# A change to a kernel

A Trainium2 kernel in raw Bass. Each change is traced through the code before it is run; then its result is given, and at the end why.

## The inputs

From the reference program:

~~~python
D_MODEL = 1024
BATCH = 1
SEQ = 256
DEPTH = 2
GRID_W = 64
CTX_LEN = 256
N_MOD = 9
RMS_EPS = 1e-6
GN_EPS = 1e-6
D_FF = 2816
NA_HEADS = 8
NA_HEAD_DIM = 64
NA_WIDTH = NA_HEADS * NA_HEAD_DIM
WIN_R = 8
WIN_C = 16
HY_WIDTH = D_MODEL - NA_WIDTH
HY_BANDS = 8
HY_EMB = 1 + 2 * HY_BANDS
HY_ORDER = 64
HY_TARGET = 1e-2
HY_FAST_PCT = 0.3
HY_SLOW_PCT = 1.5
EVEN_IN = 3 * NA_WIDTH + 3 * HY_WIDTH
EVEN_CAT = NA_WIDTH + HY_WIDTH
RET_HEADS = 4
RET_KEY_DIM = D_MODEL // RET_HEADS
RET_VAL_DIM = 2 * RET_KEY_DIM
RET_QK = RET_HEADS * RET_KEY_DIM
RET_V = RET_HEADS * RET_VAL_DIM
RET_IN = 2 * RET_QK + 2 * RET_V
RET_CHUNK = 128
ROPE_BASE = 10000.0
DEPTH_2 = 1
HEAD_DIM = 64
MIX_WIDTH = D_MODEL
N_HEADS = MIX_WIDTH // HEAD_DIM
N_HEADS_B = N_HEADS // 4
N_HEADS_A = N_HEADS - N_HEADS_B
WIDTH_A = N_HEADS_A * HEAD_DIM
WIDTH_B = N_HEADS_B * HEAD_DIM
DILATED_PATTERNS = ((128, 1), (512, 4), (2048, 16))
DIL_BLOCK = 128
MOBA_BLOCK = 256
MOBA_TOPK = 3
MOBA_QCHUNK = 64
def setup_inputs(seed=0):
    out = dict(first_inputs(seed))
    for name, value in second_inputs(seed + 1).items():
        if name != "x":
            out[name + "_2"] = value
    return out
def setup_inputs(seed=0):
    import zlib
    import numpy as np
    out = dict(_drawn_inputs(seed))
    spreads = {}
    factors = {'na_q_gain': 8.0,
     'na_k_gain': 8.0,
     'na_rpb': 8.0,
     'hy_conv_b': 8.0,
     'hy_fb1': 6.974,
     'hy_fb2': 6.078,
     'hy_fb3': 5.008,
     'hy_freq': 8.0,
     'g_out_b_2': 3.424,
     'g_cross_2': 8.0,
     'g_mem_2': 8.0,
     'g_ffn2_2': 3.884}
    for name, (base, spread) in spreads.items():
        noise = np.random.default_rng([zlib.crc32(name.encode()), seed]).standard_normal(out[name].shape)
        drawn = base * np.exp(spread * noise) if base else spread * noise
        out[name] = jnp.asarray(drawn.astype(out[name].dtype))
    for name, factor in factors.items():
        out[name] = (out[name] * factor).astype(out[name].dtype)
    return out
~~~

## The kernel

This version passes the check below. Parts that the changes do not touch are left out, as marked.

~~~python
import math
from contextlib import ExitStack
import numpy as np
import concourse.bass as bass
from concourse import mybir
ACT = mybir.ActivationFunctionType
ALU = mybir.AluOpType
AXX = mybir.AxisListType.X
F32 = mybir.dt.float32
F16 = mybir.dt.float16
P = 128
D = 1024
DC = D // P
SEQ = 256
# ... lines 15 to 27 left out
RET_HEADS = 4
KC_MAX = FC // 2
W_SCALE = 64.0
def shape_constants():
# ... lines 32 to 62 left out
    inv = np.stack([icos, isin], 0).reshape(2, 2, P, SEQ).transpose(2, 0, 1, 3)
# ... lines 64 to 91 left out
    return {n: np.ascontiguousarray(a, dtype=f) for n, a in dict(
        k_mats=mats, k_head_spread=head_spread, k_fwd=fwd, k_inv=inv, k_emb=emb.T, k_window=window, k_na_mask=na_mask,
        k_onehot=onehot, k_rel_mask=rel_mask, k_rope=rope, k_ret=ret).items()}
def program(nc, io, out):
    ctx = ExitStack()
    with ctx:
# ... lines 98 to 114 left out
        lg = sb("lg", [P, 2 * RET_HEADS])
        lgt = sb("lgt", [P, 8, 2 * RET_HEADS])
        inv = sb("inv", [P, SEQ])
# ... lines 118 to 126 left out
        PS = ctx.enter_context(nc.psum_tensor("PS", [P, 8, 512], F32))
# ... lines 128 to 192 left out
        lo_ready = sem("lo_ready")
        block_used = sem("block_used")
        units_drained = sem("units_drained")
# ... lines 196 to 226 left out
        rm_ready, rc_ready, rq_ready, rv_ready, ri_ready, rr_ready, rn_ready = (
            sem(n) for n in ("rm_ready", "rc_ready", "rq_ready", "rv_ready", "ri_ready", "rr_ready", "rn_ready"))
# ... lines 229 to 257 left out
        GEMMS = []
        def gemm(name, kind, w, kc, blocks, T, cols, rhs, parts=1, tok=False, dest=None, scale=1.0, gate=None, ffn=None, need=(), need_2=None, norm=None):
            g = dict(name=name, kind=kind, w=w, kc=kc, blocks=blocks, T=T, cols=cols, rhs=rhs, parts=parts, tok=tok,
                     dest=dest, scale=scale, gate=gate, ffn=ffn, units=blocks // parts, need=list(need), need_2=need_2, norm=norm, mods=0, m0=0, packed=name == "ret_g", late=None, N=T)
# ... lines 262 to 303 left out
        G["gr"] = gemm("ret_g", "store", w["ret_in"][0][:, 4096:], DC, 8, SEQ, 256, x_rhs, dest=gr)
# ... lines 305 to 336 left out
        def drained(g):
            return g["u0"] + g["units"]
# ... lines 339 to 375 left out
        def drained_chunk(g):
            return lambda c: (early_added, g["r"] + 1) if c == DC - 2 else (units_drained, g["u0"] + c // 2 + 1)
# ... lines 378 to 381 left out
        def gain_norm(name, wait, src=X, h=XH, l=XL, sq=SQ):
# ... lines 383 to 390 left out
        SUM_BANKS = [(2, 3)] * (RET_HEADS - 1) + [(5, 4)]
# ... lines 392 to 404 left out
        def _(sp):
# ... lines 406 to 425 left out
            for g in GEMMS:
                wv = g["w"].rearrange("(c p) n -> p c n", p=P)
                def pair(i, slot_free, g=g, wv=wv):
                    for k in range(2):
                        for t in range(2):
# ... lines 431 to 433 left out
                            elif g["cols"] == 256:
# ... lines 435 to 478 left out
                elif isinstance(g["cols"], list):
                    for i in range(n):
                        pair(i, split_before(i))
                elif begin < n:
# ... lines 483 to 486 left out
        def _(pe):
# ... lines 488 to 523 left out
            def pe_gemm(g, between={}):
# ... lines 525 to 531 left out
                def one(k, kp, pair, w, u, first=False, early=False):
                    if kp == 0 and not (isinstance(u, int) and u < 2):
                        pe.wait_ge(units_drained, u - 1)
# ... lines 535 to 547 left out
                    elif first and g["name"] == "mix_out":
# ... lines 549 to 553 left out
                    elif first and g["name"] == "even_out":
# ... lines 555 to 561 left out
                    elif first and g["norm"] is not None:
# ... lines 563 to 580 left out
                def turn_of(i, mods, first=False):
                    for b in range(2 * g["parts"]):
# ... lines 583 to 587 left out
                        elif mods:
# ... lines 589 to 617 left out
            def pe_kv(n):
# ... lines 619 to 621 left out
                if q == 0:
                    pe.wait_ge(units_drained, G["kc"]["u0"] + max(j - 1, 0))
# ... lines 624 to 643 left out
            def pe_attend(span, values_stored, fill=None):
                lo, hi = span
                for u in range(lo, hi + 3):
# ... lines 647 to 661 left out
                    if lo <= v < hi:
                        pe.wait_ge(probs_ready, v + 1)
                        if v == lo:
                            pe.wait_ge(units_drained, values_stored)
# ... lines 666 to 715 left out
            def filter_step(n):
# ... lines 717 to 725 left out
                elif n == 3:
# ... lines 727 to 739 left out
            gi = {g["name"]: g for g in GEMMS}
            pe_gemm(gi["ffn_0a_in"])
            pe_gemm(gi["ffn_0a_out"], {b: lambda b=b: filter_step(b) for b in range(5)} | {7: lambda: pe.wait_ge(filt_ready, 5)})
            pe_gemm(gi["even_u"])
            pe_gemm(gi["even_qk"])
# ... lines 745 to 758 left out
            pe_gemm(gi["even_v"], {0: turn_z})
# ... lines 760 to 762 left out
                ins = mm(PS[32 * (t % 4):32 * (t % 4) + 32, 4, :], head_sum[t], qk_square[:, t, :], start=(t < 4), stop=(t >= 4),
                         skip_group_check=True)
            ins.then_inc(qk_ms, 1)
            pe.wait_ge(dft_back, 32)
            pe.wait_ge(units_drained, drained(gi["even_v"]))
            spectrum(0)
            pe.wait_ge(qk_root, 1)
            pe.wait_ge(heads_back, 16)
            for half in range(2):
                for t in range(4 * half, 4 * half + 4):
                    if t >= 4:
                        pe.wait_ge(qk_ready, t - 3)
                    mm(PS[:, 1 + t % 4, :], head_spread[:, t, :], head_root[:, :], start=True, stop=True).then_inc(qk_rstd, 1)
                spectrum(1, range(2 * half, 2 * half + 2))
            pe.wait_ge(qk_ready, 8)
            pe.wait_ge(spec_copied, 8)
            def na_score(u):
                part, hp, tiles = NA_UNITS[u]
                if u >= 2:
                    pe.wait_ge(na_probs, NA_EXPS[u - 1])
                for qt in tiles:
                    for h in range(2):
                        rows, k0, q0 = slice(64 * h, 64 * h + 64), SEQ * part, SEQ * part + P * qt
                        ins = mm(PS[:, 4 + 2 * (u % 2) + h, k0 * qt:k0 * qt + BOTH - k0], na_q[rows, hp, q0:q0 + P], qk1[rows, 4 + hp, k0:BOTH],
                                 start=True, stop=True, skip_group_check=True)
                ins.then_inc(na_scores, 1)
            def na_turn(u):
                part, hp, tiles = NA_UNITS[u]
                for h in range(2):
                    pe.wait_ge(na_normed, 2 * u + h + 1)
                    if u >= 1:
                        pe.wait_ge(na_copied, 2 * (u - 1) + h + 1)
                    for i in range(4):
                        at = i if part == 0 else 2 * (i % 2) + i // 2
                        ins = turn(PS[:, 2 + h, P * at:P * at + P], na_p[:, 2 * (u % 2) + h, P * i:P * i + P], eye)
                    ins.then_inc(na_turned, 1)
            def na_values(u):
                part, hp, tiles = NA_UNITS[u]
                e, n = hp + 4 * part, P * len(tiles)
                pe.wait_ge(na_copied, 2 * u + 2)
                if e >= 2:
                    if e < 6:
                        pe.wait_ge(na_low, e - 1)
                    else:
                        pe.wait_ge(ot_lo, e - 5)
                for i in range(BOTH // n):
                    for h in range(2):
                        at = 64 * (2 * hp + h)
                        ins = mm(PS[64 * h:64 * h + 64, e % 2, P * tiles[0]:P * tiles[0] + n], V1[:, 2 * part + i, at:at + 64],
                                 probsT[:, h, n * i:n * i + n], start=(i == 0), stop=(i == BOTH // n - 1), skip_group_check=True)
                ins.then_inc(ot_turned if part else na_out, 1)
            pe.wait_ge(units_drained, drained(gi["even_v"]))
            for u in range(len(NA_UNITS) + 3):
                if u < len(NA_UNITS):
                    na_score(u)
                if u >= 3:
                    na_values(u - 3)
                if 2 <= u < len(NA_UNITS) + 2:
                    na_turn(u - 2)
            pe.wait_ge(y_ready, 4)
            pe.wait_ge(ot_lo, 4)
            for c in range(4):
                if c >= 2:
                    pe.wait_ge(hy_out, c - 1)
                for s in range(2):
                    for n in range(4):
                        ins = mm(PS[:, 2 + c % 2, SEQ * s:SEQ * s + SEQ], hy_spec[s][n][:, P * c:P * c + P], idft[:, n, :],
                                 start=(n == 0), stop=(n == 3), skip_group_check=True)
                ins.then_inc(inv_mm, 1)
            pe_gemm(gi["even_out"])
            pe_gemm(gi["ffn_0b_in"])
            pe_gemm(gi["ffn_0b_out"])
            pe_gemm(gi["ffn_1a_in"])
            pe_gemm(gi["ffn_1a_out"])
            pe_gemm(gi["ret_q"])
            pe_gemm(gi["ret_k"])
            def rotary(t):
                if t in (0, 8):
                    pe.wait_ge(units_drained, drained(gi["ret_q"] if t < 8 else gi["ret_k"]))
                if t >= 2:
# ... lines 843 to 849 stand in the diff
                        pe.wait_ge(rp_ready, n - 1)
                    for c in range(2):
# ... lines 852 to 857 stand in the diff
                for e in range(4):
                    for t in range(4):
                        ins = mm(PS[:, 6 + e // 2, SEQ * (e % 2):SEQ * (e % 2) + SEQ], Vr[:, t, 512 * h + P * e:512 * h + P * e + P],
                                 ret_p[:, 4 * (h % 2) + t, :], start=(t == 0), stop=(t == 3), skip_group_check=True)
                    ins.then_inc(ry_ready, 1)
            def ret_sum(h):
                for e in range(4):
                    pe.wait_ge(ryc_ready, 4 * h + e + 1)
                    ins = mm(PS[:, SUM_BANKS[h][0], 0:SEQ], ones, ret_y[:, 4 * (h % 2) + e, :], start=(e == 0), stop=(e == 3))
                ins.then_inc(rm_ready, 1)
            def ret_squares(h):
                for e in range(4):
# ... lines 870 to 882 stand in the diff
            rotary_pair(0)
# ... lines 884 to 891 stand in the diff
            pe_gemm(gi["ffn_2a_in"])
            pe_gemm(gi["ffn_2a_out"])
            pe_gemm(gi["mix_q"])
            pe.wait_ge(mem_loaded, 16 * 4)
            for c in range(DC):
                if c >= 2:
                    pe.wait_ge(mem_ready, c - 1)
                for t in range(2):
                    ins = turn(PS[:, 6 + c % 2, P * t:P * t + P], mem_tok[:, t, P * c:P * c + P], eye)
                ins.then_inc(mem_turned, 1)
            pe.wait_ge(rstd_held, LATE_AT[7] + 1)
            for t in range(2):
                ins = turn(PS[:, BANK_N + 1, P * t:P * t + P], RR[:, P * t:P * t + P], eye)
            ins.then_inc(rstd_turned, 1)
            pe_gemm(gi["mix_k"])
            pe_sums(MEM_NORM, range(DC))
            pe_gemm(gi["mix_v"], {0: lambda: pe_spread(MEM_NORM)})
            pe.wait_ge(units_drained, drained(gi["mix_k"]))
            pe.wait_ge(h_ready, HH0[MEM_NORM + 1])
            pe.wait_ge(xl_ready, H0[MEM_NORM + 1])
            def rel_sum(p):
                group = p // PAIRS_A
                pe.wait_ge(rel_held, p + 1)
                if p == PAIRS_A:
                    pe.wait_ge(rel_probs, 4 * PAIRS)
                ins = mm(PS[:, SUMS[group], 0:SEQ], ones, rel_sq[:, p % 2, :], start=(p in (0, PAIRS_A)),
                         stop=(p in (PAIRS_A - 1, PAIRS - 1)), skip_group_check=True)
                ins.then_inc(rel_summed, 1)
            done = 0
            for p in range(PAIRS + 1):
                if p < PAIRS:
                    if p:
                        pe.wait_ge(rel_probs, 4 * p)
                    for qt in range(2):
                        nk = P * (qt + 1)
                        for h in range(2):
                            rows = slice(64 * h, 64 * h + 64)
                            ins = mm(PS[:, 4 + h, P * qt:P * qt + nk], qk2[rows, p, P * qt:P * qt + P], qk2[rows, 8 + p, 0:nk],
                                     start=True, stop=True, skip_group_check=True)
                    ins.then_inc(rel_scores, 1)
                if p >= 2:
                    rel_sum(p - 2)
                for _ in range(2 if p < PAIRS else 0):
                    pe_kv(done)
                    done += 1
                if p >= 1:
                    if p == 1:
                        pe.wait_ge(units_drained, drained(gi["mix_v"]))
                    for h in range(2):
                        pe.wait_ge(rel_normed, 2 * (p - 1) + h + 1)
                        if p >= 2:
                            pe.wait_ge(rel_copied, 2 * (p - 2) + h + 1)
                        for i in range(3):
                            ins = turn(PS[:, 2 + h, P * i:P * i + P], rel_p[:, 2 * ((p - 1) % 2) + h, P * i:P * i + P], eye)
                        ins.then_inc(rel_turned, 1)
                for _ in range(2 if p < PAIRS - 1 else 1):
                    pe_kv(done)
                    done += 1
                if p >= 1:
                    pe.wait_ge(rel_copied, 2 * (p - 1) + 2)
                    if p >= 2:
                        pe.wait_ge(rel_held, p - 1)
                    for i in range(2):
                        for h in range(2):
                            at = 64 * (2 * (p - 1) + h)
                            ins = mm(PS[64 * h:64 * h + 64, 0, P * i:SEQ], V2[:, i, at:at + 64], rel_pT[:, h, SEQ * i:SEQ * i + SEQ - P * i],
                                     start=(i == 0), stop=(i == 1), skip_group_check=True)
                    ins.then_inc(rel_out, 1)
            rel_sum(PAIRS - 1)
            pe_gemm(gi["mix_out"])
            pe_gemm(gi["cross_q"])
            pe.wait_ge(units_drained, drained(gi["cross_q"]))
            pe_attend(CROSS, drained(gi["cross_q"]))
            pe.wait_ge(out_done, CROSS[1])
            pe_turn_out(O2, 2, range(8), 12)
            pe_gemm(gi["cross_out"])
            pe_gemm(gi["ffn_2b_in"])
            pe_gemm(gi["ffn_2b_out"])
            for c in range(DC):
                pe.wait_ge(h_ready, HH0[11] + c + 1)
# ... lines 972 to 976 left out
        def _(act):
# ... lines 978 to 1012 left out
            def act_gemm(g, after, between={}):
                n, T, u0 = g["blocks"] // 2, g["T"], g["u0"]
                def silu(i, k):
                    if g["late"] is not None:
                        bias = shift_out[:, k, 0:1] if g["N"] > T else 0.0
                        act.wait_ge(units_drained, u0 + k + 1 + 2 * i)
# ... lines 1019 to 1022 left out
                def hidden(i, k):
                    if g["late"] is not None:
                        act.wait_ge(hidden_ready, FC * LATE_FFNS.index(g["name"]) + k + 1 + 2 * i)
                    else:
                        act.wait_ge(units_drained, u0 + k + 1 + 2 * i)
# ... lines 1028 to 1104 left out
            def act_root(n):
                T = NORMS[n]["T"]
                act.wait_ge(inv_ready, n + 1)
                act.activation(root[:, 0:T // 4], inv[:, 0:T // 4], ACT.Sqrt, scale=float(D)).then_inc(root_ready, 1)
# ... lines 1109 to 1168 left out
            def filter_step(n):
# ... lines 1170 to 1172 left out
                elif n == 4:
# ... lines 1174 to 1184 left out
            def convolve(n):
                tile, dst = conv_tile(n)
                if n == 0:
                    act.wait_ge(units_drained, drained(G["u1"]))
# ... lines 1189 to 1201 left out
            def qk_squares():
                act.wait_ge(units_drained, drained(G["qk1"]))
# ... lines 1204 to 1209 left out
                    act.wait_ge(spec_mm, 4 * s + n + 1)
                    copy(hy_spec[s][n], PS[:, (5, 6, 7, 0)[n], :]).then_inc(spec_copied, 1)
                    if s == 0 and n == 1:
                        act.wait_ge(qk_inv, 1)
                        act.activation(head_root[:, :], head_inv[:, :], ACT.Sqrt).then_inc(qk_root, 1)
                        act.activation(warm[:, 0:1], mats[:, 1, 0:1], ACT.Exp)
            def na_exps(u):
                part, hp, tiles = NA_UNITS[u]
                act.wait_ge(na_max, u + 1)
                n = BOTH // len(tiles)
                for h in range(2):
                    for j in range(len(tiles)):
                        at = na_at + NA_EXPS[u] + h * len(tiles) + j
                        act.activation(na_p[:, 2 * (u % 2) + h, n * j:n * j + n], PS[:, 4 + 2 * (u % 2) + h, n * j:n * j + n], ACT.Exp,
                                       bias=stats[:, 0, at:at + 1], accum_out=stats[:, 1, at:at + 1]).then_inc(na_probs, 1)
            def na_copies(u):
                for h in range(2):
                    act.wait_ge(na_turned, 2 * u + h + 1)
                    if u >= 1:
                        act.wait_ge(*((na_out, u) if u <= NA_LAT else (ot_turned, u - NA_LAT)))
                    copy(probsT[:, h, :], PS[:, 2 + h, :]).then_inc(na_copied, 1)
            def na_hold(u):
                part, hp, tiles = NA_UNITS[u]
                if tiles[-1] == 1:
                    act.wait_ge(*((ot_turned, u - NA_LAT + 1) if part else (na_out, u + 1)))
                    back = PS[:, (hp + 4 * part) % 2, 0:SEQ].rearrange("p (q n) -> p q n", q=2)[:, :, ::-1]
                    copy(XH[:, hp, SEQ * part:SEQ * part + SEQ].rearrange("p (q n) -> p q n", q=2), back).then_inc(ot_hi if part else na_held, 1)
            for u in range(len(NA_UNITS) + 3):
                if u >= 3:
                    na_hold(u - 3)
                if 2 <= u < len(NA_UNITS) + 2:
                    na_copies(u - 2)
                if u < len(NA_UNITS):
                    na_exps(u)
            for c in range(4):
                act.wait_ge(hy_out, c + 1)
                copy(XH[:, 4 + c, :], hy_z[:, c, :]).then_inc(hy_hi, 1)
            run("even_out")
            run("ffn_0b_in")
            act.wait_ge(rel_vec, 1)
            act.dma_start(rel_dram, relvec[:, :]).then_inc(rel_stored, 16)
            run("ffn_0b_out", between={3: lg_step})
            run("ffn_1a_in")
            def decays(h):
                if h == 0:
                    act.wait_ge(ret_loaded, 32)
                    act.wait_ge(lg_ready, 1)
                else:
                    act.wait_ge(dec_ready, h)
                for n, (d, m) in enumerate(((h, 0), (RET_HEADS + h, 0), (h, 3), (RET_HEADS + h, 4))):
                    act.activation(ret_e[:, n, :], ret_k[:, m, :], ACT.Exp, scale=lg[:, d:d + 1]).then_inc(dec_exp, 1)
            run("ffn_1a_out", between={b: lambda h=b - 2: decays(h) for b in range(2, 2 + RET_HEADS)})
            run("ret_q")
            run("ret_k")
            run("ret_v")
            def gate(b):
                act.wait_ge(block_used, G["gr"]["w0"] + b + 1)
                act.activation(gr[:, 2 * b:2 * b + 2, :], PS[:, b % 2, :].rearrange("p (t n) -> p t n", t=2), ACT.Silu,
                               scale=1.0 / W_SCALE).then_inc(units_drained, 1)
            def outputs(h):
                if h == 0:
                    act.wait_ge(dec_ready, RET_HEADS)
                if h >= 2:
                    act.wait_ge(zl_ready, 4 * (h - 1))
                for e in range(4):
                    act.wait_ge(ry_ready, 4 * h + 2 * (e // 2) + 2)
                    copy(ret_y[:, 4 * (h % 2) + e, :], PS[:, 6 + e // 2, SEQ * (e % 2):SEQ * (e % 2) + SEQ]).then_inc(ryc_ready, 1)
            def ret_square(h):
                if h == 0:
                    act.wait_ge(rope_ready, 16)
                else:
                    act.wait_ge(rv_ready, h)
                for e in range(4):
                    act.wait_ge(rc_ready, 4 * h + e + 1)
                    act.activation(ret_sq[:, e, :], ret_y[:, 4 * (h % 2) + e, :], ACT.Square).then_inc(rq_ready, 1)
            def ret_root(h):
                act.wait_ge(ri_ready, h + 1)
                act.activation(root[:, :], inv[:, :], ACT.Sqrt).then_inc(rr_ready, 1)
            def gated(h):
                for e in range(4):
# ... lines 1290 to 1304 stand in the diff
            run("ret_out")
            run("ffn_1b_in")
            run("ffn_1b_out")
            run("ffn_2a_in")
            run("ffn_2a_out")
            run("mix_q")
            act.activation(warm[:, 1:2], mats[:, 1, 0:1], ACT.Sqrt)
            for c in range(DC):
                act.wait_ge(mem_turned, c + 1)
                copy(memX[:, c, :], PS[:, 6 + c % 2, 0:SEQ]).then_inc(mem_ready, 1)
            squares(MEM_NORM, range(DC))
            run("mix_k")
            act_root(MEM_NORM)
            run("mix_v", between={1: lambda: act_apply(MEM_NORM)})
            def kv_split(j):
                g, b = kv_next(j)
                split(g, b // 2, b % 2)
            def hold(p):
                act.wait_ge(rel_out, p + 1)
                if p >= 2:
                    act.wait_ge(rel_summed, p - 1)
                back = PS[:, 0, 0:SEQ].rearrange("p (q n) -> p q n", q=2)[:, :, ::-1]
                copy(rel_o[:, p, :].rearrange("p (q n) -> p q n", q=2), back)
                act.activation(rel_sq[:, p % 2, :].rearrange("p (q n) -> p q n", q=2), back, ACT.Square).then_inc(rel_held, 1)
            def copies(p):
                for h in range(2):
                    act.wait_ge(rel_turned, 2 * p + h + 1)
                    if p >= 1:
                        act.wait_ge(rel_out, p)
                    copy(rel_pT[:, h, :], PS[:, 2 + h, 0:3 * P]).then_inc(rel_copied, 1)
            def root_of(group):
                act.wait_ge(rel_inverse, group + 1)
                act.activation(rel_root[:, group, :], rel_inv[:, group, :], ACT.Sqrt).then_inc(rel_rooted, 1)
            for p in range(PAIRS):
                if p >= 2:
                    hold(p - 2)
                if p >= 1:
                    kv_split(p + 1)
                for h in range(2):
                    for qt in range(2):
                        act.wait_ge(rel_max, 2 * p + 2)
                        keys, n = slice(P * qt, P * qt + P * (qt + 1)), rel_at + 4 * p + 2 * h + qt
                        act.activation(rel_p[:, 2 * (p % 2) + h, keys], PS[:, 4 + h, keys], ACT.Exp, bias=stats[:, 0, n:n + 1],
                                       accum_out=stats[:, 1, n:n + 1]).then_inc(rel_probs, 1)
                if p >= 1:
                    copies(p - 1)
            hold(PAIRS - 2)
            act.activation(warm[:, 1:2], mats[:, 1, 0:1], ACT.Sqrt)
            root_of(0)
            copies(PAIRS - 1)
            for c in range(3):
                act.wait_ge(rel_scaled, c + 1)
                copy(XH[:, c, 0:SEQ], rel_o[:, c, :]).then_inc(ot_hi, 1)
                if c == 0:
                    hold(PAIRS - 1)
            for c in range(3, PAIRS_A):
                act.wait_ge(rel_pooled, c - 2)
                copy(XH[:, c, 0:SEQ], rel_o[:, c, :], col("g_out_a_2", c)).then_inc(ot_hi, 1)
            kv_split(PAIRS + 1)
            root_of(1)
            for c in range(PAIRS_A, PAIRS):
                act.wait_ge(rel_scaled, c - 2)
                copy(XH[:, c, 0:SEQ], rel_o[:, c, :]).then_inc(ot_hi, 1)
            run("mix_out")
            run("cross_q")
            act_attend(CROSS)
            act_turn_out(range(8), SEQ, 4)
            run("cross_out")
            run("ffn_2b_in")
            run("ffn_2b_out")
            for n in range(4):
                act.wait_ge(fin_turned, n + 1)
                copy(out_tok[:, n % 2, 512 * (n // 2):512 * (n // 2) + 512], PS[:, n, :]).then_inc(fin_copied, 1)
                if n >= 2:
                    act.wait_ge(fin_copied, n + 1)
                    act.dma_start(out[0, P * (n - 2):P * (n - 2) + P, :], out_tok[:, n - 2, :]).then_inc(stored, 16)
        @block.vector
        def _(dve):
            links = [0]
            def link(ins):
# ... lines 1385 to 1388 left out
            def inverse(dst, sums, n, done):
                link(ts(dst, sums, 1.0 / n, EPS, ALU.mult, ALU.add))
                dve.reciprocal(dst, dst).then_inc(done, 1)
# ... lines 1392 to 1433 left out
            def begin_mods(g):
# ... lines 1435 to 1440 left out
                elif g["mods"]:
                    for k in range(2):
                        mod_split(g["m0"], 0, k)
            def dve_gemm(g, after, between={}):
                n, T, u0, w0 = g["blocks"] // 2, g["T"], g["u0"], g["w0"]
                def product(i, k):
                    dve.wait_ge(silu_done, FC * g["ffn"] + k + 1 + 2 * i)
                    stt(ffn_g[:, k, 0:T], PS[:, 2 * k + 1, 0:T], 1.0 / W_SCALE, ffn_s[:, k, 0:T], ALU.mult, ALU.mult)\
                        .then_inc(units_drained, 1)
                def late_drain(i, k):
# ... lines 1451 to 1454 left out
                    stt(ffn_s[:, k, T:2 * T], PS[:, 2 * k, 0:T], 1.0 / W_SCALE, RR[:, :], ALU.mult, ALU.mult).then_inc(units_drained, 1)
# ... lines 1456 to 1463 left out
                def store(i, k):
                    dve.wait_ge(block_used, w0 + k + 1 + 2 * i)
                    if g["late"] is not None:
# ... lines 1467 to 1477 left out
                        ins.then_inc(units_drained, 1)
# ... lines 1479 to 1484 left out
                    ts(dst, src, g["scale"] / W_SCALE, None, ALU.mult).then_inc(units_drained, 1)
# ... lines 1486 to 1515 left out
                elif g["kind"] == "ffn":
# ... lines 1517 to 1548 left out
            def dve_resid(g, after, between={}):
# ... lines 1550 to 1558 left out
                for b in range(2, nb + 1):
                    while u < 3 and g["done"][u] <= b - 2:
                        dve.wait_ge(block_used, g["w0"] + g["done"][u] + 1)
                        add(u).then_inc(units_drained, 1)
# ... lines 1563 to 1581 left out
                add(3, (1,)).then_inc(units_drained, 1)
# ... lines 1583 to 1588 left out
            def dve_inverse(n):
                q = NORMS[n]["T"] // 4
                dve.wait_ge(ms_ready, n + 1)
                dve.reciprocal(inv[:, 0:q], PS[:, BANK_N, 0:q]).then_inc(inv_ready, 1)
# ... lines 1593 to 1660 left out
            def filter_step(n):
# ... lines 1662 to 1674 left out
                elif n == 3:
# ... lines 1676 to 1726 left out
            inverse(head_inv[:, :], PS[:, 4, :], 64, qk_inv)
# ... lines 1728 to 1732 left out
                    to, qk, root_t = (a.rearrange("p (q n) -> p q n", q=4) for a in (to, qk, root_t))
                    to = to[:, :, ::-1]
                stt(to, qk, gain, root_t, ALU.mult, ALU.mult).then_inc(qk_ready, 1)
            def na_weigh(u):
                part, hp, tiles = NA_UNITS[u]
                n, w = BOTH // len(tiles), len(tiles)
                for h in range(2):
                    at = na_at + NA_EXPS[u] + h * w
                    dve.wait_ge(na_probs, NA_EXPS[u] + (h + 1) * w)
                    link(dve.reciprocal(stats[:, 2, at:at + w], stats[:, 1, at:at + w]))
                    for j in range(w):
                        part_p = na_p[:, 2 * (u % 2) + h, n * j:n * j + n]
                        ins = ts(part_p, part_p, stats[:, 2, at + j:at + j + 1], None, ALU.mult)
                    ins.then_inc(na_normed, 1)
            def na_rest(u):
                part, hp, tiles = NA_UNITS[u]
                if tiles[-1] == 1:
                    dve.wait_ge(*((ot_hi, hp + 1) if part else (na_held, hp + 1)))
                    xl, xh = (a[:, hp, SEQ * part:SEQ * part + SEQ].rearrange("p (q n) -> p q n", q=2) for a in (XL, XH))
                    back = PS[:, (hp + 4 * part) % 2, 0:SEQ].rearrange("p (q n) -> p q n", q=2)[:, :, ::-1]
                    tt(xl, back, xh, ALU.subtract).then_inc(ot_lo if part else na_low, 1)
            dve.wait_ge(nab_ready, 16)
            for u in range(len(NA_UNITS) + 3):
                if u < len(NA_UNITS):
                    part, hp, tiles = NA_UNITS[u]
                    dve.wait_ge(na_scores, u + 1)
                    banks = slice(4 + 2 * (u % 2), 6 + 2 * (u % 2))
                    if part == 0:
                        first = 4 * hp + tiles[0]
                        link(tt(PS[:, banks, 0:SEQ], PS[:, banks, 0:SEQ], na_bias[:, first:first + 3:2, :], ALU.add))
                    at = na_at + NA_EXPS[u]
                    scores = PS[:, banks, :].rearrange("p h (j n) -> p h j n", j=len(tiles))
                    dve.tensor_reduce(stats[:, 0, at:at + 2 * len(tiles)].rearrange("p (h j) -> p h j", h=2), scores, AXX, ALU.max,
                                      negate=True).then_inc(na_max, 1)
                if 1 <= u < len(NA_UNITS) + 1:
                    na_weigh(u - 1)
                if u >= 3:
                    na_rest(u - 3)
            for c in range(5):
                if c < 4:
                    dve.wait_ge(inv_mm, c + 1)
                    link(stt(hy_tmp[:, c % 2, :], hy_z[:, c, :], col("hy_bias", c), PS[:, 2 + c % 2, :], ALU.mult, ALU.add))
                    tt(hy_z[:, c, :], hy_tmp[:, c % 2, :], hy_x0[:, c, :], ALU.mult).then_inc(hy_out, 1)
                if c >= 1:
                    dve.wait_ge(hy_hi, c)
                    tt(XL[:, 3 + c, :], hy_z[:, c - 1, :], XH[:, 3 + c, :], ALU.subtract).then_inc(hy_lo, 1)
            run("even_out")
            run("ffn_0b_in")
            mod_finish(32, 54, [(1, 0)], [(0, 8), (1, 2)], [])
            run("ffn_0b_out", between={3: lg_step})
            run("ffn_1a_in")
            mod_finish(54, MOD_BLOCKS, [(1, 1), (1, 2)], [(1, 8)], [(1, 5)])
            run("ffn_1a_out")
            run("ret_q")
            run("ret_k")
            def rotary(t):
                x = qr[:, t, :] if t < 8 else kr[:, t - 8, 0:SEQ]
                dve.wait_ge(rope_mm, t + 1)
                link(tt(rope_t[:, 2 + t % 2, :], PS[:, 4 + t % 2, 0:SEQ], rope[:, 2 * (t % 2) + 1, :], ALU.mult))
                dve.wait_ge(rope_cos, t + 1)
                tt(x, rope_t[:, t % 2, :], rope_t[:, 2 + t % 2, :], ALU.add).then_inc(rope_ready, 1)
            def decayed(h):
                for t in range(4):
                    dve.wait_ge(rs_ready, 4 * h + t + 1)
                    stt(ret_p[:, 4 * (h % 2) + t, :], PS[:, 4 + t % 2, 0:SEQ], 0.0625, decay[:, 4 * h + t, :], ALU.mult, ALU.mult)\
                        .then_inc(rp_ready, 1)
            def centre(h):
                dve.wait_ge(rm_ready, h + 1)
                for e in range(4):
                    y = ret_y[:, 4 * (h % 2) + e, :]
                    stt(y, PS[:, SUM_BANKS[h][0], 0:SEQ], -1.0 / 512, y, ALU.mult, ALU.add).then_inc(rc_ready, 1)
            def gated(h):
                dve.wait_ge(units_drained, G["gr"]["u0"] + 2 * h + 2)
                for e in range(5):
                    if e < 4:
                        y = ret_y[:, 4 * (h % 2) + e, :]
                        dve.wait_ge(rn_ready, 4 * h + e + 1)
                        tt(y, y, gr[:, 4 * h + e, :], ALU.mult).then_inc(rz_ready, 1)
                    if e >= 1:
                        n = 4 * h + e - 1
# ... lines 1813 to 1827 stand in the diff
            rotary_pair(0)
            run("ret_v", between={b: lambda b=b: rotary_pair(b + 1) for b in range(7)})
            dve.wait_ge(dec_ready, RET_HEADS)
            decayed(0)
            run("ret_g", between={b: lambda b=b: head_step(b) for b in range(8)})
            gated(RET_HEADS - 1)
            at = (N_MOD + 6) * DC
            shift, shift_hi, shift_lo = modT[:, at:at + DC, 0:1], XH[:, :, SEQ:SEQ + 1], XL[:, :, SEQ:SEQ + 1]
            link(dve.tensor_copy(shift_hi, shift))
            tt(shift_lo, shift, shift_hi, ALU.subtract)
            run("ret_out")
            run("ffn_1b_in")
            run("ffn_1b_out")
            run("ffn_2a_in")
            run("ffn_2a_out")
            run("mix_q")
            run("mix_k")
            dve.wait_ge(rstd_turned, 1)
            link(dve.tensor_copy(rstd_col[:, :], PS[:, BANK_N + 1, 0:SEQ].rearrange("p (t n) -> p t n", t=2)[:, :, 0]))
            dve_inverse(MEM_NORM)
            run("mix_v", between={1: lambda: dve_apply(MEM_NORM)})
            def kv_store(j):
                g, b = KV[j]
                src, dst = kv_stored(j)
                dve.wait_ge(block_used, g["w0"] + b + 1)
                ts(dst, src, 1.0 / W_SCALE, None, ALU.mult).then_inc(units_drained, 1)
            def kv_split(j):
                g, b = kv_next(j)
                split(g, b // 2, b % 2)
            def group_inverse(group):
                dve.wait_ge(rel_summed, (PAIRS_A, PAIRS)[group])
                inverse(rel_inv[:, group, :], PS[:, SUMS[group], 0:SEQ], (768, 256)[group], rel_inverse)
            def scaled(c):
                group = c // PAIRS_A
                dve.wait_ge(rel_rooted, group + 1)
                stt(rel_o[:, c, :], rel_o[:, c, :], col("g_out_a_2", c), rel_root[:, group, :], ALU.mult, ALU.mult).then_inc(rel_scaled, 1)
            def low(c):
                dve.wait_ge(ot_hi, 4 + c + 1)
                if 3 <= c < PAIRS_A:
                    ins = stt(XL[:, c, 0:SEQ], rel_o[:, c, :], col("g_out_a_2", c), XH[:, c, 0:SEQ], ALU.mult, ALU.subtract)
                else:
                    ins = tt(XL[:, c, 0:SEQ], rel_o[:, c, :], XH[:, c, 0:SEQ], ALU.subtract)
                ins.then_inc(ot_lo, 1)
            dve.wait_ge(rel_back, 16 * 16)
            for p in range(PAIRS):
                dve.wait_ge(rel_scores, p + 1)
                link(tt(PS[:, 4:6, 0:3 * P], PS[:, 4:6, 0:3 * P], rel_bias[:, 2 * p:2 * p + 2, :], ALU.add))
                for qt in range(2):
                    n = rel_at + 4 * p + qt
                    dve.tensor_reduce(stats[:, 0, n:n + 3:2], PS[:, 4:6, P * qt:P * qt + P * (qt + 1)], AXX, ALU.max,
                                      negate=True).then_inc(rel_max, 1)
                if p >= 1:
                    kv_store(p - 1)
                    kv_split(p + 1)
                for h in range(2):
                    n = rel_at + 4 * p + 2 * h
                    dve.wait_ge(rel_probs, 4 * p + 2 * h + 2)
                    link(dve.reciprocal(stats[:, 2, n:n + 2], stats[:, 1, n:n + 2]))
                    for qt in range(2):
                        part = rel_p[:, 2 * (p % 2) + h, P * qt:P * qt + P * (qt + 1)]
                        ins = ts(part, part, stats[:, 2, n + qt:n + qt + 1], None, ALU.mult)
                    ins.then_inc(rel_normed, 1)
            group_inverse(0)
            scaled(0)
            scaled(1)
            low(0)
            scaled(2)
            for c in range(1, 4):
                low(c)
            group_inverse(1)
            low(4)
            low(5)
            kv_store(PAIRS - 1)
            scaled(6)
            scaled(7)
            low(6)
            low(7)
            kv_split(PAIRS + 1)
            run("mix_out")
            run("cross_q")
# ... lines 1908 to 1913 left out
        def _(pool):
# ... lines 1915 to 1926 left out
            for n, name in enumerate(("ret_logit_f", "ret_logit_b")):
                src = bass.AP(tensor=io[name].tensor, offset=0, ap=[[0, P], [1, RET_HEADS]])
                pool.dma_start(lg[:, RET_HEADS * n:RET_HEADS * n + RET_HEADS], src).then_inc(lg_loaded, 16)
# ... lines 1930 to 1987 left out
            for h in range(RET_HEADS):
# ... lines 1989 to 1996 left out
            for t in range(16):
                x = qr[:, t, :] if t < 8 else kr[:, t - 8, 0:SEQ]
                pool.wait_ge(units_drained, drained(G["qr"] if t < 8 else G["kr"]))
# ... lines 2000 to 2002 left out
            for h in range(RET_HEADS):
# ... lines 2004 to 2039 left out
~~~

## The check

Each version is built for the chip and then run in the instruction-level simulator with its race detector on. The run must end, and the outputs must be finite and agree with the reference within bounds. A version can fail by a data race, a semaphore race, a deadlock, NaN or inf, wrong values, a read of memory that it has not written, or a refusal by the build. The simulator fills memory that was never written with NaN and refuses most reads of bytes that still belong to an earlier tile. The race detector takes semaphore waits and drains, with what follows from them, as order. Queue order serves between TensorE's matmuls and transposes, except in the row-tile case below; on another engine it does not order a compute instruction's write after an earlier compute instruction's read, whatever the distance. It also counts as data races, when nothing orders them, two engines on one PSUM bank and 32-partition quadrant, reads included; two matmuls from different row tiles of one tiling mode into one bank and quadrant; and two Pool instructions in which different Q7 cores both read or both write the same 16 partitions, the cores being counted from each operand's start partition. A wait on an engine's compute instruction covers its earlier compute instructions. Most reads of SBUF or PSUM bytes last written under another tensor's name are refused, padding included.

## Change 1, to the kernel above

~~~diff
--- before.py
+++ after.py
@@ -843,7 +843,7 @@
                     pe.wait_ge(rope_ready, t - 1)
                 src = qr[:, t, :] if t < 8 else kr[:, t - 8, 0:SEQ]
                 mm(PS[:, 4 + t % 2, 0:SEQ], rot, src, start=True, stop=True).then_inc(rope_mm, 1)
-            def retain(h):
+            def ret_scores(h):
                 for t in range(4):
                     n = 4 * h + t
                     if n >= 2:
@@ -852,6 +852,7 @@
                         ins = mm(PS[:, 4 + t % 2, 0:SEQ], kr[:, 2 * h + c, P * t:P * t + P], qr[:, 2 * h + c, :],
                                  start=(c == 0), stop=(c == 1))
                     ins.then_inc(rs_ready, 1)
+            def ret_values(h):
                 pe.wait_ge(rp_ready, 4 * h + 4)
                 if h:
                     pe.wait_ge(ryc_ready, 4 * h)
@@ -870,13 +871,17 @@
                     pe.wait_ge(rq_ready, 4 * h + e + 1)
                     ins = mm(PS[:, SUM_BANKS[h][1], 0:SEQ], ones, ret_sq[:, e, :], start=(e == 0), stop=(e == 3))
                 ins.then_inc(rv_ready, 1)
-            def head_step(h):
-                if h:
-                    ret_sum(h - 1)
-                if h < RET_HEADS:
-                    retain(h)
-                if h:
-                    ret_squares(h - 1)
+            def head_step(b):
+                h = b // 2
+                if b % 2 == 0 and h + 1 < RET_HEADS:
+                    ret_scores(h + 1)
+                    ret_sum(h)
+                    ret_values(h + 1)
+                    ret_squares(h)
+                if b == 2 * RET_HEADS - 3:
+                    ret_sum(RET_HEADS - 1)
+                if b == 2 * RET_HEADS - 2:
+                    ret_squares(RET_HEADS - 1)
             def rotary_pair(b):
                 rotary(2 * b)
                 rotary(2 * b + 1)
@@ -884,8 +889,9 @@
             pe_gemm(gi["ret_v"], {b: lambda b=b: rotary_pair(b + 1) for b in range(7)})
             pe.wait_ge(rope_ready, 16)
             pe.wait_ge(units_drained, drained(gi["ret_v"]))
-            head_step(0)
-            pe_gemm(gi["ret_g"], {2 * h + 1: lambda h=h: head_step(h + 1) for h in range(RET_HEADS)})
+            ret_scores(0)
+            ret_values(0)
+            pe_gemm(gi["ret_g"], {b: lambda b=b: head_step(b) for b in range(7)})
             pe_gemm(gi["ret_out"])
             pe_gemm(gi["ffn_1b_in"])
             pe_gemm(gi["ffn_1b_out"])
@@ -1290,15 +1296,18 @@
                     act.wait_ge(rz_ready, 4 * h + e + 1)
                     copy(ZH[4 * h + e], ret_y[:, 4 * (h % 2) + e, :]).then_inc(zh_ready, 1)
             def head_step(b):
+                h = b // 2
                 gate(b)
-                if b % 2:
-                    h = b // 2 + 1
-                    ret_square(h - 1)
-                    if h < RET_HEADS:
-                        outputs(h)
-                    ret_root(h - 1)
-                elif b:
-                    gated(b // 2 - 1)
+                if b % 2 == 0 and h + 1 < RET_HEADS:
+                    ret_square(h)
+                    outputs(h + 1)
+                    ret_root(h)
+                elif b % 2 and h + 1 < RET_HEADS:
+                    gated(h)
+                if b == 2 * RET_HEADS - 3:
+                    ret_square(RET_HEADS - 1)
+                if b == 2 * RET_HEADS - 2:
+                    ret_root(RET_HEADS - 1)
             outputs(0)
             run("ret_g", between={b: lambda b=b: head_step(b) for b in range(8)})
             gated(RET_HEADS - 1)
@@ -1813,15 +1822,17 @@
                         dve.wait_ge(zh_ready, n + 1)
                         tt(ZL[n], ret_y[:, 4 * (h % 2) + e - 1, :], ZH[n], ALU.subtract).then_inc(zl_ready, 1)
             def head_step(b):
-                if b % 2:
-                    h = b // 2 + 1
-                    centre(h - 1)
-                    if h < RET_HEADS:
-                        decayed(h)
-                    dve.wait_ge(rv_ready, h)
-                    inverse(inv[:, :], PS[:, SUM_BANKS[h - 1][1], 0:SEQ], 512, ri_ready)
-                elif b:
-                    gated(b // 2 - 1)
+                h = b // 2
+                if b % 2 == 0:
+                    if h + 1 < RET_HEADS:
+                        decayed(h + 1)
+                        centre(h)
+                    dve.wait_ge(rv_ready, h + 1)
+                    inverse(inv[:, :], PS[:, SUM_BANKS[h][1], 0:SEQ], 512, ri_ready)
+                elif h + 1 < RET_HEADS:
+                    gated(h)
+                if b == 2 * RET_HEADS - 3:
+                    centre(RET_HEADS - 1)
             def rotary_pair(b):
                 rotary(2 * b)
                 rotary(2 * b + 1)
~~~

### Trace

1. The diff, in order.
 - PE `retain(h)` becomes `ret_scores(h)` (banks 4 and 5, `rs_ready`, waits on `rp_ready`) and `ret_values(h)` (banks 6 and 7, `ret_p`, `Vr`, `ry_ready`, waits on `rp_ready` and `ryc_ready`).
 - PE `head_step(b)` runs scores(h+1), sum(h), values(h+1), squares(h) at b=0,2,4, then sum(3) at b=5 and squares(3) at b=6.
 - The PE prologue is `ret_scores(0)`, `ret_values(0)`; the `ret_g` hooks move from 1,3,5,7 to 0..6.
 - ACT `head_step`: `ret_square`, `outputs`, `ret_root` move to even b and `gated` to odd b; the tail is `ret_square(3)` at 5 and `ret_root(3)` at 6.
 - DVE `head_step`: `decayed(h+1)`, `centre(h)`, inverse(h) at even b, `gated(h)` at 1,3,5, `centre(3)` at 5, inverse(3) at 6.

2. The unrolled queues.
 - PE: S0 V0 | b0: S1 sum0 V1 sq0 | b2: S2 sum1 V2 sq1 | b4: S3 sum2 V3 sq2 | b5: sum3 | b6: sq3.
 - ACT: out0 | b0: gate0 square0 out1 root0 | b1: gate1 gated0 | b2: gate2 square1 out2 root1 | b3: gate3 gated1 | b4: gate4 square2 out3 root2 | b5: gate5 gated2 square3 | b6: gate6 root3 | b7: gate7, then gated3.
 - DVE: dec0 | b0: dec1 centre0 inv0 | b1: gated0 | b2: dec2 centre1 inv1 | b3: gated1 | b4: dec3 centre2 inv2 | b5: gated2 centre3 | b6: inv3 | b7: nothing, then gated3.
 Every head has each stage once; at b=6 and b=7 `h + 1 < RET_HEADS` is 4 < 4, false.

3. Does the first trip b=0 close into a cycle? S1 starts at n=4 and waits `rp_ready` 3; dec0 gives 4. Its n=7 waits 6, given by dec1's first two. The dec1 waits are `rs_ready` 5..8, all from S1. sum0 waits `ryc_ready` 1..4 from out0, which precedes the hooks. V1 waits `rp_ready` 8 and `ryc_ready` 4. centre0 waits `rm_ready` 1; square0 waits `rc_ready` 1..4; sq0 waits `rq_ready` 1..4; out1 waits `ry_ready` 6 and 8 from V1, which stands before sq0; inv0 waits `rv_ready` 1; root0 waits `ri_ready` 1. Each producer stands earlier on its queue than anything that needs it. No cycle appears.

4. Middle trip b=2. `outputs(2)` has `act.wait_ge(zl_ready, 4 * (h - 1))`, that is 4. DVE gated0 at b=1 supplies it: it waits `units_drained` u0+2 (gates 0 and 1, the second at ACT b=1), `rn_ready` 1..4, and `zh_ready` 1..4 from ACT gated0, also at b=1. Gate 1 needs `block_used` w0+2, so PE block 1, which follows sq0 and needs nothing from b=2. `rn_ready` has no printed increment; its lines are left out on Pool, with root0 done at b=0. The printed chain closes.

5. Tail. At b=5 DVE gated2 waits u0+6, gate5 at ACT b=5. ACT gated2 waits `rz_ready` 9..12, which DVE gives while waiting `zh_ready` interleaved, one element behind: the e loop issues rz(e) before waiting zh(e-1). Then centre3 waits `rm_ready` 4 from PE sum3 at b=5, whose `ryc_ready` 13..16 are out3 at ACT b=4. square3 waits `rv_ready` 3 and `rc_ready` 13..16. PE sq3 at b=6 waits `rq_ready` 13..16, inv3 waits `rv_ready` 4, root3 waits `ri_ready` 4. Gate 6 needs block 6, which precedes sq3. Gate 7 needs block 7, after sq3, and sq3 needs only square3. The tail drains.

6. Is bank 2 rewritten under a reader? sum1 writes bank 2 after centre0 read it. sum1 waits `ryc_ready` 5, raised by out1, behind square0 on ACT, which waited `rc_ready` 4. So all four centre0 reads are finished. sum2 follows the same way: `ryc_ready` 9 is from out2, behind square1's `rc_ready` 8.

7. Bank 3: sq1 writes what inv0 read. sq1 waits `rq_ready` 5, from square1 at ACT b=2, behind root0 with its `ri_ready` 1 wait; the reciprocal that raises it sits after the linked read of PSUM. That orders the write. sq2 uses square2 behind root1 (`ri_ready` 2).

8. Banks 4 and 5 now carry scores for h+1 while sum(h) is outstanding; do sum banks meet them? Heads 0..2 sum in 2 and 3. Head 3 uses 5 and 4, and sum3 comes after V3's `rp_ready` 16, so dec3 has read everything. Between scores, n=4 reuses bank 4 last read by dec0's t=2, which gave `rp_ready` 3. The Trainium skill makes two engines on one bank and quadrant a collision, and these waits keep the engines apart. Score matmuls are ordered among themselves by the PE queue.

9. Banks 6 and 7: V(h) waits `ryc_ready` 4h, so outputs(h-1) is through. `outputs` waits `ry_ready` 4h+2 before bank 6 and 4h+4 before bank 7, hence after both halves are written. Bank-level separation holds.

10. `ret_p` has two head slots. dec2 writes slot 0, read by V0. Its `rs_ready` 9 wait is on S2, behind V0 and V1 on PE; MATMULs complete in program order by the Trainium skill's TensorE page, and the check counts a wait as covering earlier instructions. dec3 over V1's slot is the same with `rs_ready` 13.

11. `ret_y` slot 0 is rewritten by out2: the `zl_ready` 4 wait follows gated0's last reads on DVE, and ACT's own copies to `ZH` were waited on through `zh_ready`; sum0 finished before centre0, further up that chain. centre(h) overwrites in place only after `rm_ready` h+1, the sum's last matmul. dec1 moving ahead of centre0 touches neither `ret_y` nor bank 2.

12. The single buffers `ret_sq`, `inv`, `root`.
 - `ret_sq`: square1 waits `rv_ready` 1, so sq0 has read it; square3 waits 3.
 - `inv`: inv1 waits `rv_ready` 2, which needs `rq_ready` 8, from ACT behind root0. inv3 needs square3 at b=5, behind root2 at b=4.
 - `root`: root1 at ACT b=2 is behind gated0, which waited `rz_ready` 4, behind DVE's `rn_ready` 4, Pool's finish of head 0. The Pool lines that read `root` are left out; root2 stays behind gated1 and root3 behind gated2.

13. Semaphores: the `units_drained` increments of `ret_g` all come from ACT gates. Gate 0 waits for a PE block issued after PE waited `drained(gi["ret_v"])`, so earlier DVE increments have landed. The other counters keep one incrementing engine each in the printed lines. No semaphore race is visible.

14. Does the hook at even b exist on PE for `ret_g`, whose `packed` flag is set? The body of `pe_gemm` is left out. ACT hooks already run at all 8 values, `ret_v` hooks at 0..6 on PE, and `gate(b)` waits a `block_used` per b. This points to a per-block hook, but the packed path itself is not printed.

15. `ZH`/`ZL` aliasing is not printed. ACT writes ZH head 0 at b=1, behind out1, whose `ry_ready` 8 covers S1 and V1; before, gated0 at b=2 also followed retain(1). The relation of writes to readers of `qr`, `kr` and `Vr` is preserved head by head, though gated(h) is one block earlier relative to the gemm.

16. Weighing. No printed wait is left unsatisfied and no bank or buffer loses its ordering. The riskiest new access is sum1 into bank 2 with centre0 now later on DVE; it closes by `act.wait_ge(rc_ready, 4 * h + e + 1)` in `ret_square` ahead of `outputs`. The residual risk is the unseen hook placement and aliases. The forecast is that the version passes.

Verdict before the run: it passes the check (chance of passing: 86 in 100).

### Result

The version failed with a data race.

~~~text
PsumBankConflict: PSUM bank conflict (core 0): PE WRITE(PS) and the earlier Activation READ(PS) both use PSUM bank 1, partitions 0-31, and nothing orders them: the earlier instruction is Activation instruction #870 and engine PE is only synchronized with Activation instructions through #869.
Prior Instruction I-14306 : ACT Activation wait:S[block_used]>=130 out=[dt.float32@arena_set+9728:[[29184, 128], [1, 512]]] in=[dt.float32@PS_set+512:[[4096, 128], [1, 512]], 0, 0.015625, 0] func=ActivationFunctionType.Silu  update:S[units_drained]++1
Current Instruction I-8118 :  PE Matmult wait:S[lo_ready]>=262 out=[dt.float32@PS_set+512:[[4096, 128], [1, 256]]] in=[dt.float16@arena_set+36864:[[58368, 128], [1, 256]], dt.float16@WH_set+1408:[[5632, 128], [1, 128]]] start_tensor_calc=True stop_tensor_calc=False tile_size=(128, 128) tile_position=(0, 0) 
~~~

## Trying a fix

The Activation line is the Silu of `gate(7)`: `block_used` 130 is its block, and it reads bank `b % 2`, 1. The PE line is a starting matmul into bank 1 with `lo_ready` 262, twice 131, so likely `ret_out`'s first block, whose unit likely takes banks 0 and 1. The printed wait `units_drained, u - 1` leaves out the preceding unit, `gate(7)`. Before the change, `ret_squares(3)` ran in the hook at 7 and waited for `ret_square(3)`, which stood behind `gate(7)` on ACT. The new lines `b == 2 * RET_HEADS - 3` and `- 2` move both ahead of that gate. The repair must supply PE with the drain of all eight gates before `ret_out`. One wait there keeps the new schedule; returning the squares to 7 would undo it.

~~~diff
--- before.py
+++ after.py
@@ -893,4 +893,5 @@
             ret_values(0)
             pe_gemm(gi["ret_g"], {b: lambda b=b: head_step(b) for b in range(7)})
+            pe.wait_ge(units_drained, drained(gi["ret_g"]))
             pe_gemm(gi["ret_out"])
             pe_gemm(gi["ffn_1b_in"])
~~~

The wait counts the increment of `gate(7)`, so its read of bank 1 ends before any `ret_out` matmul. It cannot close a cycle: `gate(7)` needs only PE block 7, issued earlier, and ACT's preceding `root3` needs `ri_ready` 4, fed by squares already issued. Banks 2 and 3 stay ordered through `rq_ready` 16 and `centre(3)`. The remaining risk is an unprinted alias or hook that relied on the former tail order; it is the smaller weight. Chance of passing: 87 in 100.

The patched version passed the check.

The pass confirms that the drain of all eight gates before `ret_out` closes the reported race, and that no second fault was hidden behind it in the simulator; the version was not run on a chip. The patch is a cure and keeps the new schedule. It gives up any overlap of `gate(7)` with `ret_out`'s first matmuls. The write to bank 1 is in the message; that it belongs to `ret_out`'s first block, and that the same unit also takes bank 0, remains a reading of left-out lines, marked likely in the try.

## Why change 1 failed

The deciding rule is the check's: two engines on one PSUM bank and 32-partition quadrant need an order between them. The Trainium skill's page on PSUM agrees that a TensorE write and a ScalarE read there collide. Before the change, the wait on `rq_ready` 16 gave that order incidentally. A chip would be exposed to `PSUM_COLLISION` whenever the two overlap, and to a gate read from overwritten sums whenever the matmul writes first.

The trace in hindsight. Step 5 is true as far as it goes, but it stopped short. It noted "Gate 7 needs block 7, after sq3, and sq3 needs only square3" and ended "The tail drains": it tested the tail for deadlock, not for what `ret_out` could overwrite. Step 16's "no bank or buffer loses its ordering" is false: the last read of bank 1 lost its order, and the access named there as riskiest was not the one at fault. No step compared the old PE wait at b=7 with the new one at b=6, or asked which wait now covers the last read of bank 1.

The diff's removed and context lines gave both old queues at b=7. The printed `u - 1` wait, one drain short, should have raised the question, though the banks and further waits of `ret_out` are not printed.

Step 14's doubt whether a hook runs at even b was fair, since the packed path is not printed. The side of the block on which a hook stands could be told from the old kernel. Were the old hook 7 before block 7, squares(3) would wait for an ACT square behind `gate(7)`, which needs block 7: a deadlock. Hook 7 therefore followed its block.

To carry over. When a reschedule moves the last cross-engine wait before a phase boundary to an earlier point, list what that wait covered incidentally, above all the last PSUM drains, and find the wait that orders the next phase's first writes to those banks.
